# A change to a kernel

A Trainium2 kernel in Tile for eight cores. Each change is traced through the code before it is run; then its result is given, and at the end why.

## The inputs

From the reference program:

~~~python
D_MODEL = 1024
BATCH = 1
SEQ = 512
DEPTH = 1
N_BRANCH = 4
BRANCH_WIDTH = 512
EPS = 1e-6
Q_BLOCK = 128
GM_GROUPS = 4
GM_CHUNK = 128
GM_GROUP_DIM = BRANCH_WIDTH // GM_GROUPS
DSA_HEADS = 4
DSA_HEAD_DIM = BRANCH_WIDTH // DSA_HEADS
DSA_LATENT = 128
IDX_HEADS = 4
IDX_DIM = 64
TOPK_MAX = 256
CONV_WIDTH = 3
FOX_HEADS = 4
FOX_HEAD_DIM = BRANCH_WIDTH // FOX_HEADS
W = BRANCH_WIDTH
IN_SPLITS = (
    W, W, W,
    W, DSA_LATENT, IDX_HEADS * IDX_DIM, IDX_DIM, IDX_HEADS, W,
    W, W, W, W,
    W, W, W, FOX_HEADS, W,
    N_BRANCH * D_MODEL,
)
IN_WIDTH = sum(IN_SPLITS)
kernel_name = "hybrid_parallel_gated_mixers"
_drawn_inputs = setup_float32
def setup_float32(seed: int = 0) -> dict:
    key = jax.random.key(0)
    ks = jax.random.split(key, 16)
    f32 = jnp.float32
    nrm = lambda k, shp, sc: jax.random.normal(k, shp, f32) * sc
    return {
        'x': nrm(ks[0], (BATCH, SEQ, D_MODEL), 1.0),
        'norm_g': 1.0 + nrm(ks[1], (DEPTH, D_MODEL), 0.05),
        'w_in': nrm(ks[2], (DEPTH, D_MODEL, IN_WIDTH), D_MODEL ** -0.5),
        'gm_ln_g': 1.0 + nrm(ks[3], (DEPTH, W), 0.05),
        'gm_ln_b': nrm(ks[4], (DEPTH, W), 0.02),
        'gm_w_s': nrm(ks[5], (DEPTH, GM_GROUPS, GM_CHUNK, GM_CHUNK), GM_CHUNK ** -0.5),
        'gm_b_s': 1.0 + nrm(ks[6], (DEPTH, GM_GROUPS, GM_CHUNK), 0.1),
        'dsa_kv_g': 1.0 + nrm(ks[7], (DEPTH, DSA_LATENT), 0.05),
        'dsa_w_uk': nrm(ks[8], (DEPTH, DSA_HEADS, DSA_LATENT, DSA_HEAD_DIM), DSA_LATENT ** -0.5),
        'dsa_w_uv': nrm(ks[9], (DEPTH, DSA_HEADS, DSA_LATENT, DSA_HEAD_DIM), DSA_LATENT ** -0.5),
        'conv_w': nrm(ks[10], (DEPTH, CONV_WIDTH, W), CONV_WIDTH ** -0.5),
        'fox_b_f': jax.random.uniform(ks[11], (DEPTH, FOX_HEADS), f32, minval=1.0, maxval=4.0),
        'w_branch': nrm(ks[12], (DEPTH, N_BRANCH, W, D_MODEL), W ** -0.5),
        'w_out': nrm(ks[13], (DEPTH, D_MODEL, D_MODEL), 0.5 * D_MODEL ** -0.5),
        'final_g': 1.0 + nrm(ks[14], (D_MODEL,), 0.05),
    }
def setup_float32(seed=0):
    import zlib
    import numpy as np
    out = dict(_drawn_inputs(seed))
    spreads = {}
    factors = {'gm_ln_g': 8.0, 'gm_ln_b': 51.332, 'gm_b_s': 3.536, 'dsa_kv_g': 8.0, 'fox_b_f': 29.088}
    for name, (base, spread) in spreads.items():
        noise = np.random.default_rng([zlib.crc32(name.encode()), seed]).standard_normal(out[name].shape)
        drawn = base * np.exp(spread * noise) if base else spread * noise
        out[name] = __import__('jax').numpy.asarray(drawn.astype(out[name].dtype))
    for name, factor in factors.items():
        out[name] = (out[name] * factor).astype(out[name].dtype)
    return out
def setup_inputs():
    return {k: jnp.asarray(v).astype(jnp.bfloat16) for k, v in setup_float32(0).items()}
~~~

## The kernel

This version passes the check below. Parts that the changes do not touch are left out, as marked.

~~~python
from concourse import mybir
import concourse.bass as bass
import numpy as np
from concourse.libnrt import PhysicalAddress, get_dma_mask_from_physical, physical_to_logical_core_id
BF = mybir.dt.bfloat16
F32 = mybir.dt.float32
F32R = mybir.dt.float32r
I16 = mybir.dt.int16
AF = mybir.ActivationFunctionType
ALU = mybir.AluOpType
GROUPS = [list(range(8))]
BIG = 2.0 ** 100
SCALE = 128.0 ** -0.5
NB = 16
def input_shard_spec():
    g = ("core_b", "hbm")
    return {
        "x": (None, ("core_a", "core_b", "hbm"), None),
        "gm_w_s": (None, g, None, None),
        "gm_b_s": (None, g, None),
        "gm_ln_g": (None, g),
        "gm_ln_b": (None, g),
        "fox_b_f": (None, g),
    }
def _chip_cores(arm, node):
    cores = range(arm % 128 // 8 * 8, arm % 128 // 8 * 8 + 8)
    return {physical_to_logical_core_id(k, node) % 8: k for k in cores}
def _positions():
    i = np.arange(128)
    pos = np.zeros((8, 128, 3), np.float32)
    for r in range(8):
        pos[r, :, 0] = 64 * r + i % 64
        for qt in range(2):
            pos[r, :, 1 + qt] = 256 * qt + 64 * (i // 32) + 32 * (r // 4) + i % 32
    return pos
def kernel(tc, ins, outs):
    nc = tc.nc
    pos_d = nc.inline_tensor(_positions(), name="pos_tab")
    out = outs[0]
    win = ins["w_in"][0].rearrange("(k p) c -> p k c", p=128)
    v, s, t, g = nc.vector, nc.scalar, nc.tensor, nc.gpsimd
    E = mybir.EngineType
    with tc.sbuf_pool(name="sb", bufs=1) as pool, tc.psum_pool(name="ps", bufs=1) as pp, tc.manual_schedule(
        engines={E.PE, E.Activation, E.DVE, E.Pool, E.SP}
    ):
        def T(name, shape, dt=BF, tag=None, bufs=1):
            if tag is None:
                return pool.tile(shape, dt, name=name)
            return pool.tile(shape, dt, name=name, tag=tag, bufs=bufs)
        def F2(name, shape=(128, 512)):
            return T(name, list(shape), F32, "f2k", 8)
        def P(name, shape, dt, tag, bufs):
            return pp.tile(list(shape), dt, name=name, tag=tag, bufs=bufs)
        def pj(name, shape=(128, 512), dt=F32):
            return P(name, shape, dt, "pj", 3)
        def at(name, shape=(128, 512), dt=F32):
            return P(name, shape, dt, "at", 2)
        def sm(name, shape=(128, 512), dt=F32):
            return P(name, shape, dt, "sm", 1)
        def br(name, shape=(128, 512), dt=F32):
            return P(name, shape, dt, "br", 2)
        def gate(dst):
            g.memset(dst[(slice(0, 1),) * len(dst.shape)], 0.0)
        def load(dst, src):
            nc.sync.dma_start(out=dst, in_=src)
        x_hr = T("x_hr", [128, 512])
        load(x_hr[:], ins["x"][0].rearrange("r (a c) -> a r c", a=2))
# ... lines 68 to 74 stand in the diff
        ident = identf[:]
        g.memset(ident, 1.0)
        g.affine_select(out=ident, in_=ident, pattern=[[1, 128]], compare_op=ALU.is_equal, fill=0.0, base=0, channel_multiplier=-1)
        identb = T("identb", [128, 128])
        v.tensor_copy(out=identb[:], in_=ident)
        i2t = T("i2t", [128, 2, 64], F32)
        i2 = i2t[:].rearrange("p a b -> p (a b)")
        for a in range(2):
            v.tensor_tensor(out=i2t[:, a, :], in0=ident[:, 0:64], in1=ident[:, 64:128], op=ALU.add)
        w_sp = [T("w_sp%d" % i, [128, 4, 452]) for i in range(2)]
        for i in range(2):
            load(w_sp[i][:], win[:, 4 * i:4 * i + 4, 2048:2500])
        kvg = T("kvg", [128, 128])
        load(kvg[:], ins["dsa_kv_g"][0].partition_broadcast(128))
        pid = nc.sync.partition_id()
        h_i = pid % 4
        p_i = pid // 4
        vpid = nc.vector.partition_id()
        vp = vpid // 4
        pos = T("pos", [128, 3], F32)
        load(pos[:], pos_d[bass.ds(pid, 1), :, :].rearrange("a p c -> (a p) c"))
        def wtile(name, n):
            return T(name, [128, 8, n])
# ... lines 98 to 104 stand in the diff
        g.memset(ones_r[:], 1.0)
        ones_f = T("ones_f", [128, 128], F32)
        g.memset(ones_f[:], 1.0)
        cnts = T("cnts", [128, 18], F32)
        g.memset(cnts[:], 1.0e9)
        eps = T("eps", [128, 1], F32)
        g.memset(eps[:], 1e-6)
        cand0 = T("cand0", [128, 1], F32)
        g.memset(cand0[:], 1.0)
        cst = T("cst", [128, 8, 2, 66])
        g.memset(cst[:, 0, :, 0:2], 0.0)
        lsx = T("lsx", [128, 8], F32)
        g.memset(lsx[:], 0.0)
        steps = T("steps", [128, 17], F32)
        g.memset(steps[:, 0:1], -32767.0)
        for m in range(16):
            g.memset(steps[:, 1 + m:2 + m], 2.0 ** (15 - m))
        trit = T("trit", [128, 128], F32)
        tri = trit[:]
        g.memset(tri, 1.0)
        g.affine_select(out=tri, in_=tri, pattern=[[1, 128]], compare_op=ALU.is_ge, fill=0.0, base=0, channel_multiplier=-1)
        kidx = T("kidx", [128, 512], F32)
        g.iota(kidx[:], pattern=[[1, 512]], base=0, channel_multiplier=0, allow_small_or_imprecise_dtypes=True)
        hall = [T("hall%d" % i, [128, 4, 8, 64]) for i in range(2)]
        tall = T("tall", [128, 2, 512])
        zq_r = T("zq_r", [128, 8, 2, 64])
        c_r = T("c_r", [128, 8, 2, 66])
        g_r = [T("g_r%d" % i, [128, 8, 2, 64]) for i in range(2)]
        st_r = T("st_r", [128, 8, 2, 6], F32)
        ya_r = T("ya_r", [128, 8, 64])
        yas = T("yas", [128, 8, 64])
        g.memset(yas[:], 0.0)
        yd_r = T("yd_r", [128, 8, 32])
        fin_r = T("fin_r", [128, 7, 512])
        kvt = T("kv", [128, 2, 258], F32)
        kv = kvt[:].bitcast(BF)
        kv_f = kvt[:, :, 256:258]
        shared = [kvt[:], hall[0][:], hall[1][:], tall[:], zq_r[:], c_r[:], g_r[0][:], g_r[1][:], st_r[:], ya_r[:], yd_r[:], fin_r[:]]
        with tc.collective(replica_groups=GROUPS, shared_outs=shared, sems=13) as cc:
            def a2a(i, dst, src):
                cc.remote_dma_broadcast_einops(dst, src, remote_sem=cc.sems[i], rearrange="R p (S f) -> S p R f")
# ... lines 146 to 166 stand in the diff
            v.tensor_copy(out=norm_g[:], in_=ng_p[:])
# ... lines 168 to 189 stand in the diff
                    out=hown[hf][:], in0=xt_p[:, :, hf, :],
                    in1=norm_g[:, 4 * hf:4 * hf + 4].unsqueeze(2).to_broadcast([128, 4, 64]), op=ALU.mult)
                cc.remote_dma_broadcast_einops(
                    hall[hf][:].rearrange("p k r f -> p (k r f)"), hown[hf][:].rearrange("p k f -> p (k f)"),
                    remote_sem=cc.sems[hf], repeat="R p (j f) -> S p (j R f)", sizes=dict(f=64))
            for hf in range(2):
                recv(hf, hall[hf])
            v.tensor_tensor(out=lo[:], in0=xg[:], in1=hi[:], op=ALU.subtract)
            def H(k):
                return hall[k // 4][:, k % 4].rearrange("p r f -> p (r f)")
            def rows_d(k):
                return H(k).rearrange("p (r a f) -> p r a f", r=8, a=2)[:, :, bass.ds(tp, 1), :].rearrange("p r a f -> p r (a f)")
            def rows_a(k, c, n):
                return H(k)[:, bass.ds(tp * 256 + c, n)]
# ... lines 204 to 260 stand in the diff
            g.tensor_scalar(out=cneg[:], in0=kidx[:], scalar1=pos[:, 0:1], scalar2=-32768.0, op0=ALU.is_gt, op1=ALU.mult)
            w_zq = wtile("w_zq", 256)
            load(w_dv[:, :, 0:128], win[:, :, bass.ds(6084 + h_i * 128, 128)])
            load(w_dv[:, :, 128:129], win[:, :, bass.ds(6596 + h_i, 1)])
            w_av = wtile("w_av", 128)
            wload(w_av, 512 + h_i * 128, 128)
            w_dq = wtile("w_dq", 128)
            wload(w_dq, 5060 + h_i * 128, 128)
            bff = T("bff", [128, 1])
# ... lines 270 to 291 stand in the diff
            for i in range(2):
                v.tensor_scalar(out=wsel[64 * i:64 * i + 64, :], in0=wsb[:, 2 * i:2 * i + 2], scalar1=0.0, scalar2=2.0, op0=ALU.is_ge, op1=ALU.mult)
            wd = [T("wd%d" % i, [128, 128]) for i in range(2)]
            for i in range(2):
                v.scalar_tensor_tensor(out=wd[i][:], in0=i2, scalar=wsel[:, i:i + 1], in1=i2, op0=ALU.mult, op1=ALU.subtract)
            dots = [at("dots0"), at("dots1")]
            for i in range(2):
# ... lines 299 to 304 stand in the diff
                v.scalar_tensor_tensor(out=sw[:, 1, i, :], in0=dots[i][:], scalar=0.0, in1=sw[:, 0, i, :], op0=ALU.max, op1=ALU.subtract)
            s.copy(out=kv[:, bass.ds(ap, 1), 0:256], in_=kd_p[:].unsqueeze(1))
            vd_p = pj("vd_p", (128, 2, 129))
            sc_p = sm("sc_p")
            def mm_vd(c):
                for k in range(8):
                    t.matmul(vd_p[:, c, :], lhsT=rows_a(k, 128 * c, 128), rhs=w_dv[:, k, :], start=k == 0, stop=k == 7)
            def mm_sc(l):
                for i in range(2):
                    t.matmul(sc_p[:], lhsT=wd[i][:], rhs=sw[:, l, i, :], start=l + i == 0, stop=l + i == 2)
            mm_sc(0)
            mm_vd(0)
            mm_sc(1)
            mm_vd(1)
            s.copy(out=kv[:, bass.ds(ap, 1), 256:512].rearrange("p a (c f) -> p (a c) f", c=2), in_=vd_p[:, :, 0:128])
            s.copy(out=kv_f[:, bass.ds(ap, 1), :], in_=vd_p[:, :, 128].unsqueeze(1))
            pairs = [(a, b) for c in range(0, 128, 8) for a in range(c, c + 8) for b in range(c, c + 8) if abs(physical_to_logical_core_id(a, 0) - physical_to_logical_core_id(b, 0)) == 4]
            (kv_inc,) = {bin(get_dma_mask_from_physical(a, b)).count("1") for a, b in pairs}
            for arm in tc.SwitchCoreId([E.Pool], n=128):
                rank = arm.logical % 8
                chip = _chip_cores(int(arm), arm.node_id_4)
                to = PhysicalAddress.from_phys(chip[rank ^ 4], node_id=arm.node_id_4)
                cc.remote_dma(
                    kvt[:, rank // 4, :], kvt[:, rank // 4, :], remote_sem=cc.sems[12], pid=to.pnc, routing_id=to.rid,
                    dma_engine_mask=get_dma_mask_from_physical(chip[rank], chip[rank ^ 4]))
            cc.wait_inc(cc.sems[12], kv_inc, acquire=[kvt[:]])
# ... lines 331 to 336 stand in the diff
            cmd = []
            for qt in range(2):
                m = T("cmd%d" % qt, [128, 512])
                g.tensor_scalar(out=m[:], in0=kidx[:], scalar1=pos[:, 1 + qt:2 + qt], scalar2=-BIG, op0=ALU.is_gt, op1=ALU.mult)
                cmd.append(m)
            s0 = F2("s0")
            v.tensor_tensor(out=s0[:], in0=sc_p[:], in1=c01[:], op=ALU.mult)
            mx = T("mx", [128, 1], F32)
            v.tensor_reduce(out=mx[:], in_=s0[:], axis=mybir.AxisListType.X, op=ALU.max, apply_absolute_value=True)
            v.tensor_scalar(out=mx[:], in0=mx[:], scalar1=1e-30, scalar2=1.0 / 32000, op0=ALU.max, op1=ALU.mult)
            inv = T("inv", [128, 1], F32)
            v.reciprocal(out=inv[:], in_=mx[:])
            qs = T("qs", [128, 512], I16)
            v.scalar_tensor_tensor(out=qs[:], in0=s0[:], scalar=inv[:], in1=cneg[:], op0=ALU.mult, op1=ALU.add)
            ff = T("ff", [128, 4], F32)
            R = {}
            queues = {e: [] for e in ("PE", "ACT", "DVE", "POOL", "SP")}
            done = set()
            def op(eng, name, deps=()):
                def reg(fn):
                    queues[eng].append((name, tuple(deps), fn))
                    return fn
                return reg
            def flush():
                while any(queues.values()):
                    moved = False
                    for e in queues:
                        while queues[e] and all(d in done for d in queues[e][0][1]):
                            nm, _, fn = queues[e].pop(0)
                            fn()
                            done.add(nm)
                            moved = True
                    assert moved, {e: q[0][:2] for e, q in queues.items() if q}
            zf = zq_r[:].rearrange("p r b f -> p (r b) f")
            cf = c_r[:].rearrange("p r b f -> p (r b) f")
            def gf(n):
                return g_r[n < 2][:].rearrange("p (n r) b f -> p n (r b) f", n=2)[:, n % 2]
            vas = F2("vas", (128, 2, 128))
            st = T("st", [128, 2, 6], F32)
            zst = T("zst", [128, 8, 2, 64])
            gst = [T("gsta", [128, 8, 2, 64]), T("gstb", [128, 8, 2, 64])]
            ls, pre = lsx[:, 0:4], lsx[:, 4:8]
            wb = {n: T("wb%d" % n, [128, 4, 1024]) for n in range(4)}
            w_uk = T("w_uk", [128, 4, 128])
            w_uv = T("w_uv", [128, 4, 128])
            cw = T("cw", [128, 3, 4])
            cw12 = T("cw12", [12, 128])
            fg = T("fg", [128, 512])
            w_o = [T("w_o%d" % i, [128, 2, 1024]) for i in range(4)]
            wov = ins["w_out"][0].rearrange("(k p) c -> p k c", p=128)
            def wb_load(n):
                for i in range(2):
                    load(wb[n][:, 2 * i:2 * i + 2, :], ins["w_branch"][0, n].rearrange("(w p) d -> p w d", p=128)[:, 2 * i:2 * i + 2, :])
            def wb_part(n, i):
                load(wb[n][:, 2 * i:2 * i + 2, :], ins["w_branch"][0, n].rearrange("(w p) d -> p w d", p=128)[:, 2 * i:2 * i + 2, :])
            def wo_load(i):
                load(w_o[i][:], wov[:, 2 * i:2 * i + 2, :])
            @op("SP", "ld1", ["gate1"])
            def _():
                load(w_uk[:], ins["dsa_w_uk"][0].rearrange("h l d -> (h l) d").rearrange("(p j) d -> p j d", j=4))
                load(cw12[:], ins["conv_w"][0].rearrange("j (b p) -> (j b) p", p=128))
                wb_load(3)
            @op("SP", "ld3", ["gate3"])
            def _():
                wb_load(2)
                load(w_uv[:], ins["dsa_w_uv"][0].rearrange("h l d -> l h d"))
                wb_part(0, 0)
            @op("SP", "ld4", ["gate4"])
            def _():
                wb_part(0, 1)
                wb_part(1, 0)
            @op("SP", "ld5", ["gate5"])
            def _():
                wb_part(1, 1)
            @op("SP", "ld7", ["gate6"])
            def _():
                wo_load(0)
                wo_load(1)
            @op("SP", "ld6", ["gate7"])
            def _():
                wo_load(2)
                wo_load(3)
                for hf in range(2):
                    load(fg[64 * hf:64 * hf + 64, :], ins["final_g"][512 * hf:512 * hf + 512].partition_broadcast(64))
# ... lines 421 to 443 left out
            def _():
                p = R["cum"] = sm("cum_p", (128, 4))
# ... lines 446 to 449 left out
            def _():
                p = R["ck"] = sm("ck_p")
# ... lines 452 to 455 left out
            def _():
                p = R["ws"] = br("wsT_p", (128, 140), BF)
                t.transpose(p[:, 0:128], gws[:], identb[:])
                t.transpose(p[:, 128:140], cw12[:], identb[0:12, 0:12])
            pe_proj("c0", w_c, 0)
# ... lines 461 to 469 left out
            def _():
                p = R["uk"] = pj("ukT_p", (128, 4, 128), BF)
                for i in range(4):
                    t.transpose(p[:, i, :], w_uk[:, i, :], identb[:])
            @op("PE", "cn")
            def _():
                p = R["cn"] = pj("cn_p", (128, 4, 128), BF)
                for i in range(4):
                    t.transpose(p[:, i, :], tall[:, 0, 128 * i:128 * i + 128], identb[:])
# ... lines 479 to 521 left out
            def _():
                p = R["conv"] = sm("conv_p", (128, 4, 64))
# ... lines 524 to 540 left out
            def _():
                p = R["mix"] = br("mix_p", (128, 2, 128))
                t.matmul(p[:], lhsT=ones_r[:], rhs=gbs[:].unsqueeze(1).to_broadcast([1, 2, 128]), start=True, stop=False)
# ... lines 544 to 562 left out
            def act_copy(name, dep, mk, src=None):
                @op("ACT", name, [dep])
                def _():
                    d = R[name] = mk()
                    s.copy(out=d[:], in_=(src or (lambda: R[dep][:]))())
            @op("ACT", "vas", ["va"])
            def _():
                s.copy(out=vas[:], in_=R["va"][:])
            @op("ACT", "fl", ["fa"])
            def _():
# ... lines 573 to 575 left out
                s.activation(out=R["fl"][:], in_=fe[:], func=AF.Ln, bias=1.0)
            def act_z(b):
                @op("ACT", "zst%d" % b, ["z%d" % b])
                def _():
                    s.copy(out=zst[:, :, b, :], in_=R["z%d" % b][:].rearrange("p (r f) -> p r f", r=8))
            def act_g(b):
                @op("ACT", "gst%d" % b, ["g%d" % b])
                def _():
                    s.activation(out=gst[b // 2][:, :, b % 2, :], in_=R["g%d" % b][:].rearrange("p (r f) -> p r f", r=8), func=AF.Tanh, scale=0.5)
            def act_c(b):
                @op("ACT", "cst%d" % b, ["c%d" % b])
                def _():
                    cv = R["c%d" % b][:].rearrange("p (r f) -> p r f", r=8)
                    s.copy(out=cst[:, :, b, 2:66], in_=cv)
                    s.copy(out=cst[:, 1:8, b, 0:2], in_=cv[:, 0:7, 62:64])
            @op("ACT", "tab")
            def _():
                s.activation(out=warma[:], in_=warm[:, 0:1], func=AF.Tanh)
# ... lines 594 to 597 left out
            act_copy("cumb", "cum", lambda: F2("cumb", (128, 4, 128)), lambda: R["cum"][:].unsqueeze(2).to_broadcast([128, 4, 128]))
# ... lines 599 to 606 left out
            def _():
                z = R["zt"] = T("zt", [128, 16, 64])
                s.activation(out=z[:, 0:4, :], in_=zf[:, 0:4, :], func=AF.Tanh, scale=0.5)
                s.activation(out=z[:, 8:16, :], in_=zf[:, 8:16, :], func=AF.Tanh, scale=0.5)
# ... lines 611 to 613 left out
            def act_exp(nm, nk):
                @op("ACT", nm + "_e", [nm + "_lo"])
                def _():
                    e = R[nm + "_e"] = T(nm + "_e", [128, nk], BF, "ex", 3)
                    z = R[nm + "_z"] = T(nm + "_z", [128, 2], F32)
                    s.activation(out=e[:], in_=R[nm + "_lo"][:], func=AF.Exp, bias=R[nm + "_m"][:, 1:2], scale=SCALE, accum_out=z[:, 0:1])
# ... lines 620 to 624 left out
            def _():
                R["ct"] = T("ct", [128, 4, 64])
                s.activation(out=R["ct"][:], in_=cf[:, 12:16, 2:66], func=AF.Tanh, scale=0.5)
            def act_pt(nm, nk):
                act_copy(nm + "_ptb", nm + "_pt", lambda: T(nm + "_ptb", [128, nk // 128, 128]))
            def act_yd(qt):
                @op("ACT", "ydT%d" % qt, ["yd%d" % qt])
                def _():
                    if qt == 0:
                        R["ydT"] = T("ydT", [128, 256])
                    s.copy(out=R["ydT"][:, 128 * qt:128 * qt + 128], in_=R["yd%d" % qt][:])
# ... lines 636 to 644 left out
            def _():
                R["ol"] = T("ol", [128, 256])
                for j in range(2):
                    s.copy(out=R["ol"][:, 128 * j:128 * j + 128], in_=R["ol%d" % j][:])
            qj = T("qj", [128, 512], BF, tag="junk", bufs=1)
# ... lines 650 to 652 left out
            def topk(n):
                e = min(n + 3, 17)
                @op("DVE", "q%d" % n)
                def _():
                    v.tensor_scalar(out=qj[:], in0=qs[:], scalar1=cur[0][:], scalar2=None, op0=ALU.is_ge, op1=ALU.add, accum_out=cnts[:, 1 + n:2 + n])
                @op("DVE", "s%d" % n)
                def _():
                    v.scalar_tensor_tensor(out=sj[:, 0:e], in0=cnts[:, 0:e], scalar=128.0, in1=steps[:, 0:e], op0=ALU.is_ge, op1=ALU.mult, accum_out=cand[n][:])
# ... lines 661 to 670 left out
            chain("fa", [],
                  lambda: v.tensor_copy(out=bffs[:], in_=bff[:]),
                  lambda: v.tensor_scalar(out=ff[:].rearrange("p (a c) -> p a c", a=2), in0=kv_f, scalar1=bffs[:], scalar2=None, op0=ALU.add),
                  lambda: v.scalar_tensor_tensor(out=R["fa"][:], in0=ff[:], scalar=-1.0, in1=ff[:], op0=ALU.mult, op1=ALU.min))
            chain("stats", ["vas"], *[lambda c=c: v.bn_stats(out=st[:, c, :], in_=vas[:, c, :]) for c in range(2)])
            chain("lsx", ["fl"],
                  lambda: v.scalar_tensor_tensor(out=ls, in0=ff[:], scalar=0.0, in1=R["fl"][:], op0=ALU.min, op1=ALU.subtract),
                  lambda: v.tensor_tensor_scan(out=pre[:, 1:4], data0=ls[:, 0:3], data1=ls[:, 0:3], initial=0.0, op0=ALU.add, op1=ALU.bypass))
# ... lines 679 to 681 left out
            chain("av", ["st_send"],
                  lambda: v.tensor_copy(out=st4[:].rearrange("p c r x -> p r c x"), in_=st_r[:, bass.ds(vp * 4, 4), :, :]),
                  lambda: v.bn_aggr(out=mv[:, 0, :], in_=st4[:, 0, :, :].rearrange("p r x -> p (r x)")),
                  lambda: v.bn_aggr(out=mv[:, 1, :], in_=st4[:, 1, :, :].rearrange("p r x -> p (r x)")),
                  lambda: v.tensor_scalar(out=R["av"][:], in0=mv[:, :, 1], scalar1=1e-6, scalar2=None, op0=ALU.add))
# ... lines 687 to 701 left out
            def _():
                thr = cur[0]
                v.tensor_scalar(out=eq[:], in0=qs[:], scalar1=thr[:], scalar2=-BIG, op0=ALU.is_equal, op1=ALU.mult)
                v.tensor_scalar(out=qj[:], in0=qs[:], scalar1=thr[:], scalar2=None, op0=ALU.is_gt, op1=ALU.add, accum_out=n1[:, 0:1])
                R["cumq"] = F2("cumq")
                v.tensor_tensor_scan(out=R["cumq"][:], data0=eq[:], data1=eq[:], initial=0.0, op0=ALU.add, op1=ALU.bypass)
            @op("DVE", "sel1")
            def _():
                thr = cur[0]
                v.tensor_scalar(out=n1[:, 1:2], in0=n1[:, 0:1], scalar1=-128.0, scalar2=BIG, op0=ALU.add, op1=ALU.mult)
# ... lines 712 to 715 left out
            def dve_lo(nm, deps, lgk, idx, nk, bias):
                def lo_fn():
                    lo_ = R[nm + "_lo"] = T(nm + "_lo", [128, nk], F32, "f2k", 8)
                    m = R[nm + "_m"] = T(nm + "_m", [128, 2], F32)
                    v.tensor_tensor_reduce(out=lo_[:], in0=R[lgk][idx][:], in1=bias(), scale=1.0, scalar=-3.0e38, op0=ALU.add, op1=ALU.max, accum_out=m[:, 0:1])
# ... lines 721 to 727 left out
            def _():
                v.tensor_tensor(out=bb[:], in0=lt[:], in1=R["e2"][:], op=ALU.add)
            zs = T("zs", [128, 16, 64])
            @op("DVE", "zs", ["zt"])
            def _():
                zt = R["zt"]
                v.scalar_tensor_tensor(out=zs[:, 0:4, :], in0=zt[:, 0:4, :], scalar=1.0, in1=zf[:, 0:4, :], op0=ALU.add, op1=ALU.mult)
                v.scalar_tensor_tensor(out=zs[:, 8:16, :], in0=zt[:, 8:16, :], scalar=1.0, in1=zf[:, 8:16, :], op0=ALU.add, op1=ALU.mult)
# ... lines 736 to 738 left out
            def _():
                R["vn0"] = F2("vn0", (128, 2, 128))
                for c in range(2):
                    v.tensor_scalar(out=R["vn0"][:, c, :], in0=vas[:, c, :], scalar1=R["ar"][:, c:c + 1], scalar2=R["nmr"][:, c:c + 1], op0=ALU.mult, op1=ALU.add)
            def dve_dg(nm):
                def z_fn():
                    z = R[nm + "_z"]
                    v.reciprocal(out=z[:, 1:2], in_=z[:, 0:1])
                def dg_fn():
                    dg = R[nm + "_dg"] = T(nm + "_dg", [128, 128])
                    v.tensor_scalar(out=dg[:], in0=identb[:], scalar1=R[nm + "_z"][:, 1:2], scalar2=None, op0=ALU.mult)
# ... lines 750 to 765 left out
            def _():
                czs = R["czs"]
                v.scalar_tensor_tensor(out=czs[:], in0=R["ct"][:], scalar=1.0, in1=czs[:], op0=ALU.add, op1=ALU.mult)
# ... lines 769 to 771 left out
            def _():
                v.tensor_tensor(
                    out=yas[:, bass.ds(vp * 4, 4), :], in0=R["mix"][:].rearrange("p c (r f) -> p (c r) f", r=2),
# ... lines 775 to 787 left out
            def dve_last():
                @op("DVE", "add0", ["br0", "g1_send"])
                def _():
                    R["mT"] = []
                    for i in range(2):
                        o = T("bl%d" % i, [128, 4, 64])
                        v.scalar_tensor_tensor(out=o[:], in0=gf(0)[:, 4 * i:4 * i + 4], scalar=1.0, in1=R["br0"][i][:], op0=ALU.add, op1=ALU.mult)
                        m = T("mT%d" % i, [128, 4, 64])
                        v.tensor_tensor(out=m[:], in0=acc[0][:, 4 * i:4 * i + 4], in1=o[:], op=ALU.add)
                        R["mT"].append(m)
            def dve_add(n):
                @op("DVE", "add%d" % n, ["br%d" % n, "g%d_send" % (n < 2)])
                def _():
                    o = T("bo%d" % n, [128, 8, 64])
                    v.scalar_tensor_tensor(out=o[:], in0=gf(n), scalar=1.0, in1=R["br%d" % n][:], op0=ALU.add, op1=ALU.mult)
                    if acc[0] is not None:
                        o2 = T("ba%d" % n, [128, 8, 64])
                        v.tensor_tensor(out=o2[:], in0=acc[0][:], in1=o[:], op=ALU.add)
# ... lines 806 to 808 left out
            def _():
                R["ya"] = T("ya", [128, 4, 64])
                v.tensor_tensor(out=R["ya"][:], in0=ya_r[:, bass.ds(vp * 4, 4), :], in1=zs[:, 0:4, :], op=ALU.mult)
# ... lines 812 to 816 left out
            def send(name, i, tile, dst, src, dep, gated=None, a2=True):
# ... lines 818 to 824 left out
                if gated:
                    @op("POOL", gated[0])
                    def _():
                        gate(gated[1][:])
# ... lines 829 to 831 left out
            def _():
                R["ar"] = T("ar", [128, 2], F32)
                g.tensor_tensor(out=R["ar"][:], in0=R["av"][:], in1=mhalf[:, 0:2], op=ALU.pow)
            @op("POOL", "bd", ["cks"])
            def _():
                R["bd"] = []
                for qt in range(2):
                    b_ = F2("bd%d" % qt)
                    nk = 256 * (qt + 1)
                    g.tensor_tensor(out=b_[:, 0:nk], in0=R["cks"][:, 0:nk], in1=cmd[qt][:, 0:nk], op=ALU.add)
                    R["bd"].append(b_)
            @op("POOL", "vn", ["vn0"])
            def _():
                R["vn"] = T("vn", [128, 2, 128])
                g.tensor_tensor(out=R["vn0"][:], in0=R["vn0"][:], in1=lng[:].unsqueeze(1).to_broadcast([128, 2, 128]), op=ALU.mult)
                g.tensor_tensor(out=R["vn"][:], in0=R["vn0"][:], in1=lnb[:].unsqueeze(1).to_broadcast([128, 2, 128]), op=ALU.add)
# ... lines 848 to 854 left out
            def _():
                g.tensor_tensor(
                    out=diag[:], in0=identb[:].unsqueeze(1).unsqueeze(1).to_broadcast([128, 3, 4, 128]),
                    in1=cw[:].unsqueeze(3).to_broadcast([128, 3, 4, 128]), op=ALU.mult)
            done.update(["wb%d" % n for n in range(4)])
            order = {
                "PE": "va qd g0 z0 cum lgd cn z1 ck uk ws g1 c0 ql c1a lgb c1 d0_pt g2a g2 d1_pt yd0 ua yd1 b0_pt mix b1_pt g3a ol0 ol1 g3 conv o br3 br2 br1 br0",
                "ACT": "vas qdT fl zst0 tab cumb gst0 cnat zst1 cks ukT gst1 zt cst0 qlT d0_e d1_e cst1 b0_e b1_e d1_ptb ydT0 gst2 uaT ydT1 b0_ptb b1_ptb ct ol gst3",
                "DVE": "q0 s0 q1 s1 fa.0 q2 fa.1 s2 fa q3 stats.0 s3 stats q4 s4 q5 s5 lsx.0 q6 lsx s6 q7 s7 q8 s8 "
# ... lines 864 to 874 left out
            s.activation(out=warma[:], in_=warm[:, 0:1], func=AF.Sqrt)
            f_o = [sm("f_o0", (128, 384)), br("f_o1", (128, 128))]
# ... lines 877 to 883 left out
            for i in range(2):
                v.scalar_tensor_tensor(out=rr[i][:], in0=f_o[i][:], scalar=0.25, in1=x_hr[:, cut[i]], op0=ALU.mult, op1=ALU.add)
                rj = T("rj%d" % i, [128, width[i]], BF, "ex", 3)
                if i == 0:
                    s.activation(out=rj[:], in_=rr[i][:], func=AF.Square, accum_out=rs[:, i:i + 1])
                else:
                    v.tensor_tensor_reduce(out=rj[:], in0=rr[i][:], in1=rr[i][:], scale=1.0, scalar=0.0, op0=ALU.mult, op1=ALU.add, accum_out=rs[:, i:i + 1])
            rs_p = at("rs_p", (128, 1))
            for i in range(2):
                t.matmul(rs_p[:], lhsT=i2, rhs=rs[:, i:i + 1], start=i == 0, stop=i == 1)
# ... lines 894 to 897 left out
            s.activation(out=rm[:, 0:1], in_=rs_p[:], func=AF.Sqrt, scale=1.0 / 1024, bias=eps[:])
            v.reciprocal(out=rm[:, 1:2], in_=rm[:, 0:1])
# ... lines 900 to 922 left out
~~~

## The check

Each version is built for the chip and then run in the instruction-level simulator with its race detector on. The run must end, and the outputs must be finite and agree with the reference within bounds. A version can fail by a data race, a semaphore race, a deadlock, NaN or inf, wrong values, a read of memory that it has not written, or a refusal by the build. The simulator fills memory that was never written with NaN and refuses most reads of bytes that still belong to an earlier tile. Tile gives a tile its slot at its first write; tiles of one tag take their slots in the order in which the code first writes them, while other ready work may be reordered; a deadlock over slots is found when the kernel is built. The race detector takes semaphore waits and drains, with what follows from them, as order. Queue order serves between TensorE's matmuls and transposes, except in the row-tile case below; on another engine it does not order a compute instruction's write after an earlier compute instruction's read, whatever the distance. It also counts as data races, when nothing orders them, two engines on one PSUM bank and 32-partition quadrant, reads included; two matmuls from different row tiles of one tiling mode into one bank and quadrant; and two Pool instructions in which different Q7 cores both read or both write the same 16 partitions, the cores being counted from each operand's start partition. A wait on an engine's compute instruction covers its earlier compute instructions. Most reads of SBUF or PSUM bytes last written under another tensor's name are refused, padding included.

## Change 1, to the kernel above

~~~diff
--- before.py
+++ after.py
@@ -68,7 +68,7 @@
         warm = T("warm", [128, 512])
         v.memset(warm[:], 0.0)
         warma = T("warma", [128, 1])
-        s.activation(out=warma[:], in_=warm[:, 0:1], func=AF.Square)
+        s.activation(out=warma[:], in_=warm[:, 0:1], func=AF.Sqrt)
         ng8 = T("ng8", [8, 128])
         load(ng8[:], ins["norm_g"][0].rearrange("(k p) -> k p", p=128))
         identf = T("identf", [128, 128], F32)
@@ -98,7 +98,9 @@
         def wload(w, expr, n):
             load(w[:], win[:, :, bass.ds(expr, n)])
         w_dk = T("w_dk", [128, 8, 128], BF, "wka", 1)
-        wload(w_dk, 5572 + h_i * 128, 128)
+        def load_dk(i):
+            load(w_dk[:, 4 * i:4 * i + 4, :], win[:, 4 * i:4 * i + 4, bass.ds(5572 + h_i * 128, 128)])
+        load_dk(0)
         mhalf = T("mhalf", [128, 4], F32)
         g.memset(mhalf[:], -0.5)
         ones_r = T("ones_r", [1, 128])
@@ -146,21 +148,12 @@
             def recv(i, tile):
                 cc.wait_inc(cc.sems[i], 16, acquire=[tile[:]])
             warm_p = br("warm_p")
-            for i in range(6):
+            for i in range(5):
                 t.matmul(warm_p[:], lhsT=warm[:, 0:128], rhs=warm[:], start=True, stop=True)
             tpid = nc.tensor.partition_id()
             tp = tpid // 4
             apid = nc.scalar.partition_id()
             ap = apid // 4
-            sqj = T("sqj", [128, 512], BF, tag="junk", bufs=1)
-            ssq = T("ssq", [128, 1], F32)
-            s.activation(out=sqj[:], in_=x_hr[:], func=AF.Square, accum_out=ssq[:])
-            ms_p = sm("ms_p", (128, 1))
-            t.matmul(ms_p[:], lhsT=i2, rhs=ssq[:], start=True, stop=True)
-            ms = T("ms", [128, 1], F32)
-            v.tensor_scalar(out=ms[:], in0=ms_p[:], scalar1=1.0 / 1024, scalar2=1e-6, op0=ALU.mult, op1=ALU.add)
-            rstd = T("rstd", [128, 1], F32)
-            g.tensor_tensor(out=rstd[:], in0=ms[:], in1=mhalf[:, 0:1], op=ALU.pow)
             ng_p = at("ng_p", (128, 8), BF)
             t.transpose(ng_p[:], ng8[:], identb[0:8, 0:8])
             norm_g = T("norm_g", [128, 8])
@@ -168,22 +161,29 @@
             xr_p = pj("xr_p", (128, 4, 2, 64), BF)
             for j in range(4):
                 t.transpose(xr_p[:, j].rearrange("p a b -> p (a b)"), x_hr[:, 128 * j:128 * j + 128], identb[:])
-            xs = T("xs", [128, 512])
-            v.tensor_scalar(out=xs[:], in0=x_hr[:], scalar1=rstd[:], scalar2=None, op0=ALU.mult)
+            sqj = T("sqj", [128, 512], BF, tag="junk", bufs=1)
+            ssq = T("ssq", [128, 1], F32)
+            s.activation(out=sqj[:], in_=x_hr[:], func=AF.Square, accum_out=ssq[:])
+            ms_p = sm("ms_p", (128, 1))
+            t.matmul(ms_p[:], lhsT=i2, rhs=ssq[:], start=True, stop=True)
+            rstd = T("rstd", [128, 2], F32)
+            s.activation(out=rstd[:, 1:2], in_=ms_p[:], func=AF.Sqrt, scale=1.0 / 1024, bias=eps[:])
             xg = F2("xg", (128, 8, 64))
             v.tensor_tensor(
                 out=xg[:].rearrange("p (a j) f -> p a j f", a=2), in0=xr_p[:].rearrange("p j a f -> p a j f"),
                 in1=norm_g[:].rearrange("p (a j) -> p a j", a=2).unsqueeze(3).to_broadcast([128, 2, 4, 64]), op=ALU.mult)
+            v.reciprocal(out=rstd[:, 0:1], in_=rstd[:, 1:2])
+            rstd = rstd[:, 0:1]
             hi = T("hi", [128, 8, 64])
             lo = T("lo", [128, 8, 64])
             s.copy(out=hi[:], in_=xg[:])
-            for i in range(2):
+            xs = T("xs", [128, 512])
+            v.tensor_scalar(out=xs[:], in0=x_hr[:], scalar1=rstd, scalar2=None, op0=ALU.mult)
+            for i in range(4):
                 t.matmul(warm_p[:], lhsT=warm[:, 0:128], rhs=warm[:], start=True, stop=True)
             xt_p = pj("xt_p", (128, 4, 2, 64), BF)
             for j in range(4):
                 t.transpose(xt_p[:, j].rearrange("p a b -> p (a b)"), xs[:, 128 * j:128 * j + 128], identb[:])
-            for i in range(2):
-                t.matmul(warm_p[:], lhsT=warm[:, 0:128], rhs=warm[:], start=True, stop=True)
             hown = [T("hown%d" % i, [128, 4, 64]) for i in range(2)]
             for hf in range(2):
                 v.tensor_tensor(
@@ -204,57 +204,57 @@
             c_ps = br("c_ps", (64, 128))
             q_p = at("q_p", (64, 256))
             ki_p = at("ki_p", (64, 68))
-            def mm_sp(x, o, c0, n, start, stop):
-                for k in range(8):
-                    t.matmul(o, lhsT=x[:, k, :], rhs=w_sp[k // 4][:, k % 4, c0:c0 + n], start=start and k == 0, stop=stop and k == 7)
-            mm_sp(hi, c_ps[:], 0, 128, True, True)
-            mm_sp(hi, ki_p[:], 384, 68, True, False)
-            mm_sp(hi, q_p[:], 128, 256, True, False)
-            mm_sp(lo, ki_p[:], 384, 68, False, True)
-            mm_sp(lo, q_p[:], 128, 256, False, True)
+            def mm_sp(x, half, o, c0, n, start, stop):
+                for k in range(4 * half, 4 * half + 4):
+                    t.matmul(o, lhsT=x[:, k, :], rhs=w_sp[half][:, k % 4, c0:c0 + n], start=start and k == 0, stop=stop and k == 7)
+            mm_sp(hi, 0, ki_p[:], 384, 68, True, False)
+            mm_sp(hi, 0, c_ps[:], 0, 128, True, True)
+            mm_sp(hi, 0, q_p[:], 128, 256, True, False)
+            mm_sp(hi, 1, ki_p[:], 384, 68, False, False)
+            mm_sp(hi, 1, c_ps[:], 0, 128, False, True)
+            for i in range(2):
+                mm_sp(lo, i, ki_p[:], 384, 68, False, True)
+            mm_sp(hi, 1, q_p[:], 128, 256, False, False)
+            mm_sp(lo, 0, q_p[:], 128, 256, False, False)
             cj = T("cj", [64, 128])
-            cs = T("cs", [64, 1], F32)
-            s.activation(out=cj[:], in_=c_ps[:], func=AF.Square, scale=rstd[0:64, :], accum_out=cs[:])
-            cms = T("cms", [64, 1], F32)
-            g.tensor_scalar(out=cms[:], in0=cs[:], scalar1=1.0 / 128, scalar2=1e-6, op0=ALU.mult, op1=ALU.add)
-            crs = T("crs", [64, 1], F32)
-            g.tensor_tensor(out=crs[:], in0=cms[:], in1=mhalf[0:64, 0:1], op=ALU.pow)
-            tin = T("tin", [64, 1280])
+            cs = T("cs", [64, 3], F32)
+            s.activation(out=cj[:], in_=c_ps[:], func=AF.Square, scale=rstd[0:64, :], accum_out=cs[:, 0:1])
+            s.activation(out=cs[:, 1:2], in_=cs[:, 0:1], func=AF.Sqrt, scale=1.0 / 128, bias=eps[0:64, :])
+            tin = T("tin", [64, 256])
+            qin = T("qin", [64, 2, 4, 64])
             kif = T("kif", [64, 64], F32)
-            def q4(ap):
-                return ap.rearrange("p (h f) -> p h f", h=4).unsqueeze(2).to_broadcast([64, 4, 2, 64])
-            def q5(ap):
-                return ap.rearrange("p (h d f) -> p h d f", h=4, d=2)
+            wsb = T("wsb", [64, 4], F32)
+            wab = T("wab", [64, 4], F32)
             cr2 = T("cr2", [64, 1], F32)
-            v.tensor_tensor(out=cr2[:], in0=crs[:], in1=rstd[0:64, :], op=ALU.mult)
-            v.scalar_tensor_tensor(out=tin[:, 0:128], in0=c_ps[:], scalar=cr2[:], in1=kvg[0:64, :], op0=ALU.mult, op1=ALU.mult)
             v.tensor_scalar(out=kif[:], in0=ki_p[:, 0:64], scalar1=rstd[0:64, :], scalar2=None, op0=ALU.mult)
-            wab = T("wab", [64, 4], F32)
-            wsb = T("wsb", [64, 4], F32)
             v.tensor_copy(out=wsb[:], in_=ki_p[:, 64:68])
             v.tensor_copy(out=tin[:, 128:192], in_=kif[:])
             v.scalar_tensor_tensor(out=wab[:], in0=wsb[:], scalar=-1.0, in1=wsb[:], op0=ALU.mult, op1=ALU.max)
             v.tensor_tensor(out=tin[:, 192:256], in0=kif[:], in1=tin[:, 128:192], op=ALU.subtract)
-            qw = T("qw", [64, 256], F32)
-            v.tensor_tensor(
-                out=qw[:].rearrange("p (h f) -> p h f", h=4), in0=q_p[:].rearrange("p (h f) -> p h f", h=4),
-                in1=wab[:].unsqueeze(2).to_broadcast([64, 4, 64]), op=ALU.mult)
+            v.reciprocal(out=cs[:, 2:3], in_=cs[:, 1:2])
+            v.tensor_tensor(out=cr2[:], in0=cs[:, 2:3], in1=rstd[0:64, :], op=ALU.mult)
+            v.scalar_tensor_tensor(out=tin[:, 0:128], in0=c_ps[:], scalar=cr2[:], in1=kvg[0:64, :], op0=ALU.mult, op1=ALU.mult)
             tt_p = sm("tt_p", (128, 10, 64), BF)
             for j in (0, 1):
                 t.transpose(tt_p[:, j, :], tin[:, 128 * j:128 * j + 128], identb[0:64, 0:64])
+            mm_sp(lo, 1, q_p[:], 128, 256, False, True)
             tsend = T("tsend", [128, 2, 64])
             v.tensor_copy(out=tsend[:], in_=tt_p[:, 0:2, :])
             cc.remote_dma_broadcast_einops(
                 tall[:].rearrange("p x s -> p (x s)"), tsend[:].rearrange("p x f -> p (x f)"),
                 remote_sem=cc.sems[2], repeat="R p (j f) -> S p (j R f)", sizes=dict(f=64))
             recv(2, tall)
-            s.copy(out=q5(tin[:, 256:768]), in_=q4(qw[:]))
+            qw = T("qw", [64, 4, 64], F32)
+            v.tensor_tensor(
+                out=qw[:], in0=q_p[:].rearrange("p (h f) -> p h f", h=4), in1=wab[:].unsqueeze(2).to_broadcast([64, 4, 64]), op=ALU.mult)
+            s.copy(out=qin[:, 0], in_=qw[:])
             kd_p = pj("kd_p", (128, 256))
             def mm_kd(k0):
                 for k in range(k0, k0 + 4):
                     t.matmul(kd_p[:], lhsT=w_dk[:, k, :], rhs=rows_a(k, 0, 256), start=k == 0, stop=k == 7)
             w_dv = T("w_dv", [128, 8, 129])
-            gate(w_dv[:])
+            gate(w_dk[:, 4:8, :])
+            load_dk(1)
             c01 = T("c01", [128, 512])
             cneg = T("cneg", [128, 512])
             g.tensor_scalar(out=c01[:], in0=kidx[:], scalar1=pos[:, 0:1], scalar2=None, op0=ALU.is_le)
@@ -270,22 +270,12 @@
             load(bff[:], ins["fox_b_f"][0].partition_broadcast(128))
             w_g = [T("w_g%d" % i, [128, 8, 256]) for i in range(2)]
             wload(w_g[0], 9160 + pid * 256, 256)
-            gws = T("gws", [128, 128])
-            load(gws[:], ins["gm_w_s"][0, 0])
-            gbs = T("gbs", [1, 128])
-            load(gbs[:], ins["gm_b_s"][0])
-            lng = T("lng", [128, 128])
-            load(lng[:], ins["gm_ln_g"][0].partition_broadcast(128))
-            lnb = T("lnb", [128, 128])
-            load(lnb[:], ins["gm_ln_b"][0].partition_broadcast(128))
             w_c = wtile("w_c", 256)
-            v.tensor_tensor(out=q5(tin[:, 768:1280]), in0=q4(qw[:]), in1=q5(tin[:, 256:768]), op=ALU.subtract)
-            for j in range(2, 6):
-                t.transpose(tt_p[:, j, :], tin[:, 128 * j:128 * j + 128], identb[0:64, 0:64])
+            v.tensor_tensor(out=qin[:, 1], in0=qw[:], in1=qin[:, 0], op=ALU.subtract)
+            for l in range(2):
+                for h in range(4):
+                    t.transpose(tt_p[:, 2 + 4 * l + h, :], qin[:, l, h, :].unsqueeze(1).to_broadcast([64, 2, 64]), identb[0:64, 0:64])
             mm_kd(0)
-            for j in range(6, 10):
-                t.transpose(tt_p[:, j, :], tin[:, 128 * j:128 * j + 128], identb[0:64, 0:64])
-            mm_kd(4)
             qiT = T("qiT", [128, 8, 64])
             v.tensor_copy(out=qiT[:], in_=tt_p[:, 2:10, :])
             wsel = T("wsel", [128, 2], F32)
@@ -299,6 +289,7 @@
                 for l in range(2):
                     for j in range(2):
                         t.matmul(dots[i][64 * j:64 * j + 64, :], lhsT=qiT[:, 4 * l + 2 * j + i, :], rhs=tall[:, 1, :], start=l == 0, stop=l == 1)
+            mm_kd(4)
             sw = T("sw", [128, 2, 2, 512])
             for i in range(2):
                 s.activation(out=sw[:, 0, i, :], in_=dots[i][:], func=AF.Relu)
@@ -331,6 +322,14 @@
             gate(w_zq[:])
             wload(w_zq, 1024 + pid * 256 + p_i * 452 + ((pid // 2) % 2) * p_i * 3588, 256)
             wload(w_c, 3012 + pid * 256, 256)
+            gws = T("gws", [128, 128])
+            load(gws[:], ins["gm_w_s"][0, 0])
+            gbs = T("gbs", [1, 128])
+            load(gbs[:], ins["gm_b_s"][0])
+            lng = T("lng", [128, 128])
+            load(lng[:], ins["gm_ln_g"][0].partition_broadcast(128))
+            lnb = T("lnb", [128, 128])
+            load(lnb[:], ins["gm_ln_b"][0].partition_broadcast(128))
             w_au = T("w_au", [128, 8, 128], BF, "wka", 1)
             wload(w_au, h_i * 128, 128)
             wload(w_g[1], 7112 + pid * 256, 256)
~~~

### Trace

1. Diff in order.
 - `warma`: Square becomes Sqrt.
 - `w_dk` (tag "wka") loads in two halves through `load_dk`.
 - Warm matmuls on `warm_p` (tag br) go from 6 to 5, then 4 in place of 2+2.
 - The `rstd` block moves, becomes [128,2], and uses Sqrt plus reciprocal; `ms` and the Pool `pow` go.
 - `xs` moves after `hi`.
 - `mm_sp` gains `half`; the `ki_p`, `c_ps` and `q_p` groups interleave.
 - `cs` becomes [64,3]; `cms` and `crs` go.
 - `tin` shrinks to 256 columns; `qin` [64,2,4,64] is new.
 - `gate(w_dv[:])` becomes a gate on `w_dk[:, 4:8, :]`, then `load_dk(1)`.
 - Eight query transposes read a broadcast of `qin`.
 - `mm_kd(4)` moves behind the dots matmuls.
 - The `gws`, `gbs`, `lng`, `lnb` loads move behind `w_zq` and `w_c`.

2. `rstd`. `ms_p` is `i2.T @ ssq`, and row m of the product adds partitions m and m±64, so both column halves are summed on every row. Then `func=AF.Sqrt, scale=1.0 / 1024, bias=eps[:]` gives sqrt(mean+1e-6) in column 1, and `v.reciprocal(out=rstd[:, 0:1], in_=rstd[:, 1:2])` gives the value that `pow` -0.5 gave. `eps` is memset on Pool before the collective opens, so it is written before this read. ScalarE may read PSUM, and `rs_p` at the end takes the identical form. `rstd = rstd[:, 0:1]` rebinds the name to a view; `rstd[0:64, :]` and `scalar1=rstd` slice or pass that view, shape [128,1]. ACT writes column 1, DVE reads it and writes column 0, and later ACT reads column 0: Tile draws these edges from the accesses.

3. Does Sqrt precision disturb the result? The Trainium skill's ScalarE page puts measured sqrt error at 58 ULP, about 7e-6 relative. A query row's `rstd` does not enter the index scores, which are `q_p * wab` raw; the key's does, through `kif`. A 7e-6 shift could only swap almost tied keys near the selection border. Small next to bf16 outputs.

4. `mm_sp` by hand. `start=start and k == 0`, `stop=stop and k == 7`.
 - `ki_p`: hi half 0, k=0 starts, k=1..3 add; hi half 1, k=4..7, stop False; lo half 0, k=0..3, start False; lo half 1, k=7 stops. 16 matmuls, one start, one stop.
 - `c_ps`: half 0 has stop True but never reaches k=7, so no early stop; half 1 stops at 7.
 - `q_p`: hi 0 starts, hi 1, lo 0, and lo 1 after the `tin` transposes stops.
 `w_sp[half][:, k % 4]` pairs k with its half. Could one start wipe another's bits? Each tile has its own bank: `c_ps` in br, the other two in the two "at" slots. The groups never share.

5. Slots. Tag "at": `ng_p` first, then `ki_p`, `q_p`; `q_p` needs `ng_p` free, and its reader `norm_g` copy is long past. `dots0` and `dots1` then need `ki_p` (readers `kif`, `wsb`) and `q_p` (reader `qw`) released; all are earlier on DVE and depend on no dots. Tag sm: `ms_p`, `tt_p`, `sc_p`; `ms_p`'s only reader is the Sqrt. Tag br: `warm_p`, `c_ps`. Tag pj: `xr_p`, `xt_p`, `kd_p` fill three slots. No cycle here.

6. DVE and PE crossing. PE waits for `tin` before transposes 0 and 1, then runs `mm_sp(lo, 1, q_p...)`. DVE's writes to `tin` need `ki_p`, whose stop precedes on PE, and `c_ps` through ACT's Square and Sqrt into `cs`. `qw`, the first `q_p` reader, comes after `tsend`. Hence DVE never waits on a PE instruction that waits on a later DVE one. `cs[:, 0:1]` is written by ACT's accumulator and read by the next ACT instruction; Tile tracks that read after write. Column 2 is written by DVE before `cr2` reads it.

7. `tin` and `qin` cover. `tin` 0:128, 128:192 and 192:256 are each written before the two 128-column transposes. `qin[:, 0]` is written by ACT, `qin[:, 1]` by DVE from `qw` minus `qin[:, 0]`, both before the transposes. Bytes per partition: `tin` loses 2048, `qin` adds 1024; SBUF use falls.

8. Query transposes. Old: `tin` held each head twice as (h d f), column block j=2+h, or 6+h for the low part. New: `qin[:, l, h, :].unsqueeze(1).to_broadcast([64, 2, 64])` into `tt_p[:, 2 + 4 * l + h, :]`. Columns run (d f), 2×64=128, so the result is [128,64] with the head on both partition halves, same index. `qiT` reads slots 2..9, and `dots` uses `4 * l + 2 * j + i`, unchanged.

9. Is the stride-0 operand legal? A later dim is a step along the partition; the Trainium skill's SBUF page says an operand carries step/count pairs with partitions from dim 0 alone, which [64 rows][0,2][1,64] satisfies. The element type is bf16 on both sides, and the output has unit step with 64 elements, even, starting at a multiple of 128 bytes, so pairs fill aligned words. Whether the builder compares the 3-D input's shape with the 2-D output is not printed; the free count of 128 agrees with the 128 output partitions. This is a residual risk, not a finding.

10. Banks on `tt_p`. PE transposes 0,1; DVE `tsend` reads; PE transposes 2..9 write the same bank. Tile serializes different engines on one bank. All contract over partitions 0..63, one row tile.

11. `w_dk`. `load_dk(0)` fills k=0..3, `mm_kd(0)` reads k=0..3. `gate(w_dk[:, 4:8, :])` writes one element, `load_dk(1)` overwrites it, `mm_kd(4)` reads k=4..7 afterwards. Does dropping the gate on `w_dv` leave its bytes open? Both of its loads cover 0:128 and 128:129, and the gate only delayed them. `w_au` shares "wka" with one slot: its load waits for `mm_kd(4)`, which waits for dots, `qiT` and `load_dk(1)`. `load_dk(1)` stands earlier on SP and waits only for Pool after `recv(2, tall)`; `tall` arrives from `tsend`, which needs none of these loads. No ring.

12. `kd_p`: k=0 starts, the group pauses during the dots, k=7 stops. No other start touches its bank. ACT's `s.copy(out=kv...)` comes later in the code than `mm_kd(4)`.

13. Moved loads. `gws`, `gbs`, `lng`, `lnb` are read by "ws", "mix" and "vn", all run by the op queues after the new place. `q4`, `q5`, `crs` and `cms` have no remaining use in printed lines; the left-out lines cannot be checked. `mhalf` stays for "ar".

14. Weighing. No race, cycle, uncovered byte or wrong index emerged. The riskiest new access is the broadcast transpose input; `to_broadcast([64, 2, 64])` matches the 128 output partitions and reproduces the old layout. A refusal by the builder there is the main alternative. Forecast: the version should pass.

Verdict before the run: it passes the check (chance of passing: 77 in 100).

### Result

The version was refused by the build.

~~~text
AssertionError: matmul: the stationary operand (lhsT) lowers to [[512, 64], [0, 2], [1, 64]], which must be a [K, M] pattern with exactly one free dimension (got 3 dims including the partition dim); slice or rearrange lhsT so its free dims merge (the compiler back end: "RHS AP can only have one free dimension")
~~~

## Trying a fix

Step 9 left this open as a residual risk and looked at shapes and step/count pairs. In the message, [512, 64] is the 64 partitions of `qin` (row 2*4*64 = 512 elements), and [0, 2] with [1, 64] are two free dims that cannot merge. The repair must store both copies contiguously.

~~~diff
--- before.py
+++ after.py
@@ -222,5 +222,5 @@
             s.activation(out=cs[:, 1:2], in_=cs[:, 0:1], func=AF.Sqrt, scale=1.0 / 128, bias=eps[0:64, :])
             tin = T("tin", [64, 256])
-            qin = T("qin", [64, 2, 4, 64])
+            qin = T("qin", [64, 2, 4, 2, 64])
             kif = T("kif", [64, 64], F32)
             wsb = T("wsb", [64, 4], F32)
@@ -248,5 +248,5 @@
             v.tensor_tensor(
                 out=qw[:], in0=q_p[:].rearrange("p (h f) -> p h f", h=4), in1=wab[:].unsqueeze(2).to_broadcast([64, 4, 64]), op=ALU.mult)
-            s.copy(out=qin[:, 0], in_=qw[:])
+            s.copy(out=qin[:, 0], in_=qw[:].unsqueeze(2).to_broadcast([64, 4, 2, 64]))
             kd_p = pj("kd_p", (128, 256))
             def mm_kd(k0):
@@ -272,8 +272,8 @@
             wload(w_g[0], 9160 + pid * 256, 256)
             w_c = wtile("w_c", 256)
-            v.tensor_tensor(out=qin[:, 1], in0=qw[:], in1=qin[:, 0], op=ALU.subtract)
+            v.tensor_tensor(out=qin[:, 1], in0=qw[:].unsqueeze(2).to_broadcast([64, 4, 2, 64]), in1=qin[:, 0], op=ALU.subtract)
             for l in range(2):
                 for h in range(4):
-                    t.transpose(tt_p[:, 2 + 4 * l + h, :], qin[:, l, h, :].unsqueeze(1).to_broadcast([64, 2, 64]), identb[0:64, 0:64])
+                    t.transpose(tt_p[:, 2 + 4 * l + h, :], qin[:, l, h].rearrange("p d f -> p (d f)"), identb[0:64, 0:64])
             mm_kd(0)
             qiT = T("qiT", [128, 8, 64])
~~~

Each transpose now reads 128 adjacent bf16 elements, one free dim, in the old (d f) order, so `qiT` keeps its contents. ACT and DVE write both copies through the broadcast form that `q4` used before the change. `tin` and `qin` take 512 + 2048 bytes, the old tile's 2560, so space should hold. The refusal stopped the build before the race detector ran; a hidden ordering fault in the moved loads or groups is the remaining risk. Chance of passing: 84 in 100.

The patched version passed the check.

The pass confirms the cause, and the patch cures the fault. "The repair must store both copies contiguously" is too strong: the rule asks for one free dimension in each stationary operand, and stored copies are one way to it. Given up is the SBUF saving that step 7 counted: `qin` doubles, so ACT and DVE again write each head twice. No printed line repeats the slip. The patched version was not run on a chip.

## Why change 1 failed

The rule that decides the case is the build's, quoted from the compiler back end: a stationary operand has a single free dimension after merging, and a TensorE transpose takes its input as that operand. Before the change, `s.copy(out=q5(tin[:, 256:768]), in_=q4(qw[:]))` and the subtraction wrote the duplicate heads out, and the transposes read `tin[:, 128 * j:128 * j + 128]`, a plain slice.

On a chip. The build refuses this version, so no program exists and nothing reaches a chip.

The trace in hindsight. Step 9 is where the forecast failed. It asked the right question about "the stride-0 operand", but tested the input's pattern against the SBUF rule on partitions and not against the limit on a stationary operand's free dims. The matching free count of 128 was then taken as enough, and the open point became "a residual risk, not a finding".

The printed code gave a sign: every other transpose printed in full reads a plain slice with one free dimension, and in the earlier query path the copy and the subtraction each wrote every head twice. `to_broadcast` views stand as DVE, Pool and ACT inputs and as the `rhs` in the "mix" matmul, which is the moving operand, so none vouches for `lhsT`. Step 14 did name this operand as the main alternative, yet the forecast was a pass.

Step 8's layout argument holds: the patched version gives the transposes the same duplicated columns. Step 7's count holds for the change but not for the patched version, where `tin` and `qin` together take what the old `tin` took.

Step 11 lets the gate on `w_dk` wait behind `recv(2, tall)`, but `cc.wait_inc` by default executes nothing, and the gate does not access `tall`, so the gate does not wait for `tall` to arrive; the step's conclusion that there is no ring is unaffected.

To carry over. When a change feeds a TensorE transpose or an `lhsT` with a broadcast or rearranged view, write out its step and count pairs and check that the free dims merge into one; a matching element count is not enough.
